# A change to a kernel

A Trainium2 kernel in raw Bass. Each change is traced through the code before it is run; then its result is given, and at the end why.

## The inputs

From the reference program:

~~~python
D_MODEL = 1024
BATCH = 1
SEQ = 512
DEPTH = 2
N_A_LAYERS = DEPTH // 2
N_B_LAYERS = DEPTH - N_A_LAYERS
LRU_WIDTH = D_MODEL * 3 // 2
LRU_BLOCKS = 16
LRU_BLOCK_W = LRU_WIDTH // LRU_BLOCKS
CONV_WIDTH = 4
LRU_C = 8.0
N_Q_HEADS = 16
N_KV_HEADS = 2
GROUP = N_Q_HEADS // N_KV_HEADS
HEAD_DIM = 64
ATT_WIDTH = N_Q_HEADS * HEAD_DIM
WINDOW = 128
BLOCK = 128
EPS = 1e-6
DEPTH_2 = 1
H_NSA = 4
H_DIL = 6
H_SB = 6
DIL_PAIRS = ((128, 1), (512, 4), (2048, 16))
N_DIL_GROUPS = len(DIL_PAIRS)
H_PER_DIL = H_DIL // N_DIL_GROUPS
CMP_LEN = 32
CMP_STRIDE = 16
CMP_HIDDEN = 128
SEL_BLOCK = 64
SEL_TOPK = 16
WIN_NSA = 512
Q_BLOCK = 128
D_FF = 4 * D_MODEL
N_SOFTMAX_HEADS = H_NSA + H_DIL
RMS_EPS = 1e-6
NEG_INF = -1e30
FORCE_BONUS = 1e4
NSA_Q_W = H_NSA * HEAD_DIM
NSA_KV_W = 6 * HEAD_DIM
NSA_GATE_W = 3 * H_NSA
DIL_W = 3 * H_DIL * HEAD_DIM
SB_W = 3 * H_SB * HEAD_DIM
D_PROJ = NSA_Q_W + NSA_KV_W + NSA_GATE_W + DIL_W + SB_W
D_CAT = (H_NSA + H_PER_DIL + H_SB) * HEAD_DIM
def setup_inputs(seed=0):
    out = dict(first_inputs(seed))
    for name, value in second_inputs(seed + 1).items():
        if name != "x":
            out[name + "_2"] = value
    return out
def setup_inputs(seed=0):
    import zlib
    import numpy as np
    out = dict(_drawn_inputs(seed))
    spreads = {}
    factors = {'a_norm_g': 4.885,
     'a_gate_r_b': 8.0,
     'a_gate_i_b': 8.0,
     'kv_norm_g': 8.0,
     'k_norm_g': 8.0,
     'b_norm_g': 8.0,
     'q_norm_g': 8.0,
     'sinks': 27.627,
     'norm_mix_2': 18.774,
     'norm_mlp_2': 27.88,
     'qk_gain_nsa_2': 40.587,
     'qk_gain_dil_2': 53.004,
     'cmp_pe_2': 24.816}
    for name, (base, spread) in spreads.items():
        noise = np.random.default_rng([zlib.crc32(name.encode()), seed]).standard_normal(out[name].shape)
        drawn = base * np.exp(spread * noise) if base else spread * noise
        out[name] = jnp.asarray(drawn.astype(out[name].dtype))
    for name, factor in factors.items():
        out[name] = (out[name] * factor).astype(out[name].dtype)
    return out
~~~

## The kernel

This version passes the check below. Parts that the changes do not touch are left out, as marked.

~~~python
from contextlib import ExitStack
import numpy as np
import concourse.bass as bass
from concourse import mybir
F32 = mybir.dt.float32
F32R = mybir.dt.float32r
ALU = mybir.AluOpType
ACT = mybir.ActivationFunctionType
AX = mybir.AxisListType
P = 128
D = 1024
S = 512
KD = D // P
TB = S // P
R = 1536
RT = R // P
NG = 4
HD = 64
EPS = 1e-6
BIG = 1e30
UNIT = 1024
RING = 4
GATE_TILES = [(0, 0), (1, 0), (0, 1), (1, 1), (2, 1), (1, 2), (2, 2)]
U_RG = 0
U_WOUT = U_RG + 8 * NG
U_KV = U_WOUT + RT
U_GA = U_KV + 2
U_Q0 = U_GA + 2
U_Q1 = U_Q0 + 4
U_GB = U_Q1 + 4
U_BOUT = U_GB + 6
U_G0 = U_BOUT + 8
U_G1 = U_G0 + 4
U_F0 = U_G1 + 4
U_G2 = U_F0 + 1
U_W1 = U_G2 + 4
U_FA = U_W1 + 4
U_G4 = U_FA + 2
U_FB = U_G4 + 4
U_G3 = U_FB + 2
U_FC = U_G3 + 4
U_OUT2 = U_FC + 2
U_MLP = U_OUT2 + 8
MLP_CHUNKS = 4
UNITS = U_MLP + 16 * MLP_CHUNKS
U_POOL = U_GB
def xb_unit(g, i):
    return U_RG + (i if g == 0 else 6 + 8 * (g - 1) + i)
def gate_unit(g, i):
    return U_RG + (3 + i if g == 0 else 11 + 8 * (g - 1) + i)
def ri_unit(g, r):
    return U_RG + 9 + 8 * g - (3 if g == NG - 1 else 0) + r
def source_unit(u):
    for g in range(NG):
        for i in range(3):
            if u == xb_unit(g, i):
                return U_RG + 8 * g + i
            if u == gate_unit(g, i):
                return U_RG + 8 * g + 3 + i
        for r in range(2):
            if u == ri_unit(g, r):
                return U_RG + 8 * g + 6 + r
    return u
def rg_tile(g, kind, i):
    if kind == "xb":
        return (0 if g == 0 else 6 + 12 * (g - 1)) + i
    if kind == "gate":
        return (3 if g == 0 else 15 + 12 * (g - 1)) + i
    return 9 + 12 * g - (3 if g == NG - 1 else 0) + (3 if kind == "i" else 0) + i
NRG = 9
PC = {}
# ... lines 72 to 76 left out
NPAR = _at
A_P = 0
A_QRAW, A_SQH = 0, 2048
A_VS, A_KT, A_SG = 4096, 8192, 9728
A_OT, A_BIAS, A_TAB = 14208, 15232, 16512
A_SWA = A_BIAS + 768
A_HID, A_KCR, A_KCD = A_BIAS + 1024, A_BIAS + 1088, A_BIAS + 1152
A_RG = A_OT
A_END = A_TAB + 2048
# ... lines 86 to 88 left out
A_LT = 7552
A_ST, A_TMPO = A_BIAS + 512, A_BIAS + 1024
A_HIDT = A_BIAS + 512
A_QRAW1 = A_SG + 2048
A_TANH = 2560
A_YT = (3584, A_BIAS + 256)
A_VD, A_VST, A_VN, A_QN, A_KN = 8576, 10112, 11648, 12160, 13184
T_D0, T_D1, T_D2, T_DC, T_STK, T_CMP = 0, 256, 768, 1280, 1792, 1920
NTAB = 2048
# ... lines 98 to 102 left out
TURN_LAG, OUT_LAG = 5, 6
TAIL = {-1: (0,), 0: (1,), 1: (2,), TURN_LAG - 1: (3,)}
BEGUN = 4
EVAC = {"gate": "D", "G4": "A", "kcT": "A", "F": "D", "G3": "A", "dT": "A"}
F_UNIT = {0: U_F0, 1: U_FA, 4: U_FA + 1, 2: U_FB, 5: U_FB + 1, 3: U_FC, 6: U_FC + 1}
# ... lines 108 to 117 left out
    bank, free, before = {}, {}, {}
# ... lines 119 to 137 left out
def attention_one():
    batches = [dict(kind="swa", head=h, pair=h // 2, half=h % 2, last=h % 2 == 1,
                    turn=h // 2) for h in range(16)]
    groups = [dict(b=h, n=n, w=[128 if n == 0 else 256]) for h in range(16) for n in range(TB)]
    return batches, groups
def attention_two():
    def nsa(p):
        return [dict(kind=kind, head=2 * p + h, x=x, pair=p, half=h, last=(h == 1 and x == 0))
                for h in range(2) for x, kind in ((1, "sel"), (2, "win"), (0, "cmp"))]
    def stick(p):
        return [dict(kind="stick", head=2 * p + h, pair=3 + p, half=h, last=h == 1) for h in range(2)]
# ... lines 149 to 174 left out
def two_block_kernel(nc, x_d, weights_d, params_d, tables_d, swa_d, ident_d, out_d):
    BANK, FREE, BEFORE = plan()
    ctx = ExitStack()
    with ctx:
        def sb(name, shape, dt=F32):
            return ctx.enter_context(nc.sbuf_tensor(name, shape, dt))
        def sem(name):
            return ctx.enter_context(nc.semaphore(name))
        x = sb("x", [P, KD, S])
        raw = sb("raw", [P, RING, UNIT])
        wh = sb("wh", [P, RING, UNIT], F32R)
        wl = sb("wl", [P, RING, UNIT], F32R)
        yh = sb("yh", [P, RT, S], F32R)
        yl = sb("yl", [P, RT, S], F32R)
        xh = sb("xh", [P, KD, S], F32R)
        xl = sb("xl", [P, KD, S], F32R)
# ... lines 191 to 209 left out
        B = [ctx.enter_context(nc.psum_tensor(f"bank{i}", [P, 512], F32)) for i in range(8)]
        def ar(at, *shape):
            n = int(np.prod(shape))
            v = arena[:, at:at + n]
            if len(shape) == 2:
                v = v.rearrange("p (a b) -> p a b", a=shape[0])
            if len(shape) == 3:
                v = v.rearrange("p (a b c) -> p a b c", a=shape[0], b=shape[1])
            return v
        sp = ar(A_RG, 4, NG * 3)
        ub = ar(0, 3, 515)
        xcs, gts = [ar(1545 + 1536 * i, 3, 512) for i in range(2)], [ar(4617 + 1536 * i, 3, 512) for i in range(2)]
        rr, ii, aa, th3 = [ar(7689 + 1536 * i, 3, 512) for i in range(4)]
        XC = (9, 6, 9, 6)
        rg_r, rg_i = [rr] * (NG - 1) + [xcs[NG % 2]], [ii] * (NG - 1) + [ar(0, 3, 512)]
        def channel(g, i, c):
            at = (3 * g + i) * NRG + c
            return par[:, at:at + 1]
        hid, kcr, kcd = ar(A_HID, 2, 32), ar(A_KCR, HD), ar(A_KCD, P)
        tmpo = ar(A_TMPO, TB, HD)
        hidt = ar(A_HIDT, 2, P)
        def head_view(i, n):
            return v4[:, i, 0:TB * n].rearrange("p (t h) -> p t h", t=TB)
        loaded = [sem(f"raw_loaded{i}") for i in range(RING)]
        held = sem("unit_held")
        high_done = sem("high_done")
        split_done = sem("split_done")
        units_done = sem("units_done")
        in_x = [sem(f"in_x{i}") for i in range(4)]
        in_par, in_ident, in_tab = sem("in_par"), sem("in_ident"), sem("in_tab")
        ones_set = sem("ones_set")
        sq_ready = sem("sq_ready")
        sq_added = sem("sq_added")
        ssq_read = sem("ssq_read")
        root_ask, root_done = sem("root_ask"), sem("root_done")
        rx_ready = sem("rx_ready")
        diag_ready = sem("diag_ready")
        rstd_ready = sem("rstd_ready")
        xh_ready = sem("xh_ready")
        xl_ready = sem("xl_ready")
        x_new = sem("x_new")
        dve_step = sem("dve_step")
        pair_high = sem("pair_high")
        rg_high = sem("rg_high")
        xb_evac, gate_evac, xc_ready = sem("xb_evac"), sem("gate_evac"), sem("xc_ready")
        conv_done, xc_high = sem("conv_done"), sem("xc_high")
        sig_done, decay_done, decay_sq = sem("sig_done"), sem("decay_done"), sem("decay_squared")
        var_ready, var_root, y_ready = sem("var_ready"), sem("var_root"), sem("y_ready")
        pe_misc = sem("pe_misc")
        evac_a, evac_d = sem("evac_act"), sem("evac_dve")
        heads_raw = sem("heads_raw")
        heads_summed = sem("heads_summed")
        heads_normed = sem("heads_normed")
        heads_high = sem("heads_high")
        keys_zeroed = sem("keys_zeroed")
        tanh_done = sem("tanh_done")
        heads_split = sem("heads_split")
        lam_ask, lam_done = sem("lam_ask"), sem("lam_done")
        cmp_ready = sem("cmp_ready")
        up_read, up_sq, ff_ready = sem("up_read"), sem("up_squared"), sem("ff_ready")
        down_read = sem("down_read")
        stored = sem("stored")
        FREESEM = {"A": evac_a, "D": evac_d, "X": x_new, "N": ssq_read, "B": rstd_ready}
        att = {}
        for a in (1, 2):
            att[a] = {n: sem(f"{n}{a}") for n in (
                "scores", "read0_", "read1_", "read2_", "soft1", "probs", "pt_ready", "pt_even", "pt_odd",
                "o_done", "fin", "pairT", "pair_done", "esum")}
        block = ctx.enter_context(nc.Block())
        done = {}
        misc = [0]
        def by_misc(key):
            misc[0] += 1
            done[key] = (pe_misc, misc[0])
        by_misc(("ssq", 0))
        by_misc(("rstd", 0))
        for m in range(7):
            by_misc(("wout", m))
        done[("wout", 7)] = (units_done, U_KV)
        for t in range(4):
            done[("kv", t)] = (units_done, U_GA)
            done[("q0", t)] = (units_done, U_Q1)
            done[("q1", t)] = (units_done, U_GB)
            done[("G0", t)] = (units_done, U_G1)
            done[("G1", t)] = (units_done, U_F0)
            done[("G2", t)] = (units_done, U_W1)
        for j in range(8):
            u = U_GA + j if j < 2 else U_GB + j - 2
            done[("gate", j)] = (units_done, u + 1)
            done[("bout", j)] = (units_done, U_BOUT + j + 1)
            done[("out2", j)] = (units_done, U_OUT2 + j + 1)
        for j in range(7):
            done[("F", j)] = (units_done, F_UNIT[j] + 1)
        done[("hid", 0)] = done[("hid", 1)] = (units_done, U_FA)
        for key in ([("ssq", 1), ("rstd", 1), ("kT", 0), ("kT", 1)] + [("qT", j) for j in range(8)]
                    + [("ssq", 2), ("rstd", 2), ("hT", 0)] + [("nT", j) for j in range(4)] + [("kc", 0)]
                    + [key[:2] for key in ITEMS2.values() if key[0] != "F" and key[:2] not in (("G3", 3), ("G4", 3))]
                    + [("ssq", 3), ("rstd", 3)]):
            by_misc(key)
        done[("G3", 3)] = (units_done, U_G3 + 4)
        done[("G4", 3)] = (units_done, U_G4 + 4)
        def wait_done(eng, key):
            eng.wait_ge(*done[key])
        def up_bank(i, first):
            return B[(0, 1, 2, 3, 6, 7, 0, 1)[i] if first else i % 4][:]
        NORM_UNITS = {0: "g_a", 1: "g_b", 2: "g_mix", 3: "g_mlp"}
        @block.sync
        def _(sp_):
            def load(j, ahead, u):
                if ahead is not None:
                    sp_.wait_ge(split_done, ahead)
                sp_.dma_start(raw[:, j, :], weights_d[u].rearrange("a p n -> (a p) n")).then_inc(loaded[j], 16)
            sp_.dma_start(par[:], params_d).then_inc(in_par, 16)
# ... lines 323 to 344 left out
        def _(pool):
            pool.memset(hold[:], 0.0).then_inc(held, 1)
            pool.wait_ge(held, 1)
            def split(u, j, lap, first):
                pool.wait_ge(loaded[j], 16 * lap + 16)
                if not first:
                    pool.wait_ge(units_done, u - RING + 1)
                pool.tensor_tensor(hold[:], hold[:], hold[:], ALU.add).then_inc(held, 1)
                pool.tensor_scalar(wh[:, j, :], raw[:, j, :], 1.0, 1.0, ALU.mult, ALU.mult).then_inc(high_done, 1)
                pool.wait_ge(high_done, u + 1)
                pool.tensor_tensor(wl[:, j, 0:512], raw[:, j, 0:512], wh[:, j, 0:512], ALU.subtract)
                pool.tensor_tensor(wl[:, j, 512:1024], raw[:, j, 512:1024], wh[:, j, 512:1024], ALU.subtract)\
                    .then_inc(split_done, 1)
            def split_units(first, end):
                u = first
                while u < end and (u % RING or u < RING):
                    split(u, u % RING, u // RING, u < RING)
                    u += 1
                if (end - u) // RING > 0:
                    with pool.Fori(u // RING, end // RING) as lap:
                        for j in range(RING):
                            split(RING * lap + j, j, lap, False)
                for u in range(max(u, end // RING * RING), end):
                    split(u, u % RING, u // RING, False)
            def split_pair(p):
                yt = ar(A_YT[p % 2], 512)
                pool.wait_ge(att[1]["pair_done"], p + 1)
                pool.tensor_scalar(yh[:, p, :], yt, 1.0, 1.0, ALU.mult, ALU.mult).then_inc(pair_high, 1)
                pool.wait_ge(pair_high, p + 1)
                pool.tensor_tensor(yl[:, p, :], yt, yh[:, p, :], ALU.subtract).then_inc(y_ready, 1)
            assert U_GB + 6 == U_BOUT and len(ITEMS1) == 4
            done_pairs = 0
            last = U_POOL
            pool.wait_ge(split_done, U_POOL)
            for n, step in enumerate(sorted(ITEMS1)):
                while 8 * done_pairs + 7 + TURN_LAG < step:
# ... lines 381 to 387 left out
        def head_rows(h):
            return slice(HD * (h % 2), HD * (h % 2) + HD)
        def q_part(j, low):
            return (yh, yl)[low][:, j, :]
        def k_part(j, half, low):
            return (yh, yl)[low][:, 8 + 2 * j + half, :]
# ... lines 394 to 401 left out
        LOOK = 3
        def make_attention(a):
# ... lines 404 to 409 left out
            V_LAG = 2 if a == 1 else 1
            VW = HD + 1 if a == 1 else HD
            FIN_LAG = V_LAG + 1
            def strip_read(st):
                return s[f"read{st % 3}_"], st // 3 + 1
# ... lines 415 to 430 left out
            def probs_of(i):
                g = groups[i]
                if batches[g["b"]]["kind"] == "dil":
                    return ar((A_CT1, A_P, A_LT, A_P + 768)[g["n"]], sum(g["w"]))
                return ar(A_P + (A_R1 if i >= moved else 0) + width * (i % 4), width)
            def sums_of(i, w):
                return ar((A_R1 + 2048 if i >= moved else A_LT) + 512 * (i % 2), w)
# ... lines 438 to 492 left out
                def turn(i):
                    g = groups[i]
                    if i == 0 and a == 2:
                        pe.wait_ge(evac_d, FREE[("F", 4)][1])
                    pe.wait_ge(s["probs"], i + 1)
                    col0 = probs_of(i)
                    for c, blocks in g["chunks"]:
                        if c >= 2:
                            pe.wait_ge(s[("pt_even", "pt_odd")[c % 2]], c // 2)
                        for j, (_, col, _, K) in enumerate(blocks):
                            mm = pe.transpose(B[3 + c % 2][0:K, j * P:(j + 1) * P], col0[:, col:col + K], ident[:])
                        mm.then_inc(s["pt_ready"], 1)
# ... lines 505 to 521 left out
                def pair_turn(p):
                    pe.wait_ge(s["fin"], groups[pairs[p]]["b"] + 1)
                    if before7[("pair", p)]:
                        pe.wait_ge(*before7[("pair", p)])
                    for t in range(TB):
                        mm = pe.transpose(B[7][:, t * P:(t + 1) * P], otok[:, p % 2, t, :], ident[:])
                    mm.then_inc(s["pairT"], 1)
# ... lines 529 to 582 left out
                def soft2(i):
                    g = groups[i]
                    if batches[g["b"]]["kind"] != "stick":
                        return
                    act.wait_ge(*strip_read(g["strip0"]))
                    pr = probs_of(i)[:, 0:g["w"][0]]
                    act.activation(pr, pr, ACT.Exp).then_inc(s["probs"], 1)
                def copy_out(i):
                    for c, blocks in groups[i]["chunks"]:
                        if c % 2 == 1 or a == 1:
                            pt_copy(act, c, blocks, lambda o, i_: act.activation(o, i_, ACT.Copy))
# ... lines 594 to 609 left out
            def pt_copy(eng, c, blocks, copy):
                eng.wait_ge(s["pt_ready"], c + 1)
                if c >= slots:
                    eng.wait_ge(s["o_done"], last_of_chunk[c - slots] + 1)
                n, K = len(blocks) * P, blocks[0][3]
                copy(pt[0:K, c % slots, 0:n], B[3 + c % 2][0:K, 0:n]).then_inc(s[("pt_even", "pt_odd")[c % 2]], 1)
            def stick_count(i):
                return sum(1 for g in groups[:i] if batches[g["b"]]["kind"] == "stick")
            def dve_part(dve, link, item):
                def bias_part(at, w):
                    return ar(A_QN + at - 256, w) if at >= 256 else bias[:, at:at + w]
                def make_bias(b):
# ... lines 622 to 683 left out
                def copy_out(i):
                    for c, blocks in groups[i]["chunks"]:
                        if c % 2 == 0 and a == 2:
                            pt_copy(dve, c, blocks, dve.tensor_copy)
# ... lines 688 to 720 left out
                def pair_out(p):
# ... lines 722 to 731 left out
                    else:
                        link(dve.tensor_copy(yh[:, to, :], B[7][:]))
                        dve.tensor_tensor(yl[:, to, :], B[7][:], yh[:, to, :], ALU.subtract).then_inc(s["pair_done"], 1)
                for i in range(-LOOK, ng + OUT_LAG):
                    if 0 <= i + LOOK < ng:
# ... lines 737 to 748 left out
        def slope10(i):
            return float(np.exp2(np.float32(-8.0) * np.float32(i + 1) / np.float32(10)))
# ... lines 751 to 753 left out
        def _(pe):
            def three(out, lh, ll, rh, rl, start, stop):
                pe.matmul(out, lh, rh, start=start, stop=False)
                pe.matmul(out, lh, rl, start=False, stop=False)
                return pe.matmul(out, ll, rh, start=False, stop=stop)
            def tile(w, j, k):
                return w[:, j, k * P:(k + 1) * P]
            def feature_major(u, j, out, ah, al, n=KD, ready=None, ks=None):
                pe.wait_ge(split_done, u + 1)
                for k in ks or range(n):
                    if ready:
                        pe.wait_ge(ready[0], ready[1] + ready[2] * k)
                    mm = three(out, tile(wh, j, k), tile(wl, j, k), ah[:, k, :], al[:, k, :], k == 0, k == n - 1)
                if k == n - 1:
                    mm.then_inc(units_done, 1)
            def free(key):
                if BEFORE[key]:
                    who, value = BEFORE[key]
                    pe.wait_ge(FREESEM[who], value)
            def token_major(u0, units, width, name, ah, al, ready=None):
                per = KD // units
                for u in range(u0, u0 + units):
                    pe.wait_ge(split_done, u + 1)
                    for kk in range(per):
                        k = (u - u0) * per + kk
                        if ready:
                            pe.wait_ge(ready[0], ready[1] + ready[2] * k)
                        cols = slice(kk * (UNIT // per), kk * (UNIT // per) + width)
                        for t in range(TB):
                            if k == 0:
                                free((name, t))
                            ts = slice(t * P, (t + 1) * P)
                            mm = three(B[BANK[(name, t)]][:, 0:width], ah[:, k, ts], al[:, k, ts],
                                       wh[:, u % RING, cols], wl[:, u % RING, cols], k == 0, k == KD - 1)
                    mm.then_inc(units_done, 1)
            def gate_tile(j, ks=None):
                u = done[("gate", j)][1] - 1
                if j < 4:
                    free(("gate", j))
                feature_major(u, u % RING, B[BANK[("gate", j)]][:], xh, xl,
                              ready=(xl_ready, 2 * KD + 1, 1) if j == 0 else None, ks=ks)
            def sum_squares(q, bank):
                pe.wait_ge(sq_added, (KD - 1) * (q + 1))
                for t in range(TB):
                    mm = pe.matmul(bank[:, t:t + 1], ar(A_P, S)[:, t * P:(t + 1) * P], ones[:, 0:1],
                                   start=t == 0, stop=t == TB - 1, skip_group_check=True)
                mm.then_inc(pe_misc, 1)
            def spread_rstd(q, bank):
                pe.wait_ge(diag_ready, q + 1)
                pe.matmul(bank[:], ones[:], ar(A_BIAS, 512), start=True, stop=True).then_inc(pe_misc, 1)
            pe.wait_ge(ones_set, 1)
            def rg_bank(n):
                if n in (6, 7):
                    pe.wait_ge((ssq_read, rstd_ready)[n - 6], 1)
                for g in range(NG):
                    for i in range(3):
                        if n - 8 == rg_tile(g, "xb", i):
                            pe.wait_ge(xb_evac, 3 * g + i + 1)
                        if n - 8 == rg_tile(g, "gate", i):
                            pe.wait_ge(gate_evac, 3 * g + i + 1)
                        if n - 8 == rg_tile(g, "r", i):
                            pe.wait_ge(sig_done, 6 * g + i + 1)
                        if n - 8 == rg_tile(g, "i", i):
                            pe.wait_ge(sig_done, 6 * g + 3 + i + 1)
                return B[n % 8][:]
            def branch_tile(g, i, ks=None):
                u = xb_unit(g, i)
                feature_major(u, u % RING, rg_bank(rg_tile(g, "xb", i)), xh, xl, ready=(xl_ready, 1, 1) if g == 0 else None, ks=ks)
            def rg_gate_tile(g, i):
                u = gate_unit(g, i)
                feature_major(u, u % RING, rg_bank(rg_tile(g, "gate", i)), xh, xl)
            def gate_products(g):
                for r in range(2):
                    u = ri_unit(g, r)
                    pe.wait_ge(split_done, u + 1)
                    for n, (ki, o) in enumerate(GATE_TILES):
                        t = rg_tile(g, "ri"[r], o)
                        first = n == 0 or GATE_TILES[n - 1][1] != o
                        if first:
                            rg_bank(t)
                        if r == 0:
                            pe.wait_ge(xc_ready, 3 * g + ki + 1)
                        mm = three(B[t % 8][:], tile(wh, u % RING, n), tile(wl, u % RING, n), yh[:, XC[g] + ki, :],
                                   yl[:, XC[g] + ki, :], first, n == 6 or GATE_TILES[n + 1][1] != o)
                    mm.then_inc(units_done, 1)
            for ks in (range(0, 4), range(4, 6), range(6, 8)):
                branch_tile(0, 0, ks)
                branch_tile(0, 1, ks)
            sum_squares(0, B[6])
            branch_tile(0, 2)
            spread_rstd(0, B[7])
            for i in range(3):
                rg_gate_tile(0, i)
            for g in range(1, NG):
                for i in range(3):
                    branch_tile(g, i)
                gate_products(g - 1)
                for i in range(3):
                    rg_gate_tile(g, i)
            gate_products(NG - 1)
            pe.wait_ge(gate_evac, 3 * NG)
            for k in range(9):
                u = U_WOUT + k
                pe.wait_ge(split_done, u + 1)
                pe.wait_ge(y_ready, k // 3 + 1)
                for m in range(KD):
                    if k == 0 and m >= 2:
                        pe.wait_ge(sig_done, 6 * NG - 6 + m - 1)
                    mm = three(B[m][:], tile(wh, u % RING, m), tile(wl, u % RING, m), yh[:, k, :], yl[:, k, :], k == 0, False)
                mm.then_inc(units_done, 1)
            pe.wait_ge(split_done, U_WOUT + 12)
            pe.wait_ge(y_ready, NG)
            for m in range(KD):
                for k in range(9, 12):
                    u = U_WOUT + k
                    mm = three(B[m][:], tile(wh, u % RING, m), tile(wl, u % RING, m), yh[:, k, :], yl[:, k, :], False, k == 11)
                    if m == KD - 1:
                        mm.then_inc(units_done, 1)
                if m < KD - 1:
                    mm.then_inc(pe_misc, 1)
            token_major(U_KV, 2, 256, "kv", yh, yl, ready=(xl_ready, KD + 1, 1))
            free(("ssq", 1))
            sum_squares(1, B[BANK[("ssq", 1)]])
            gate_tile(0)
            gate_tile(1)
            free(("rstd", 1))
            spread_rstd(1, B[BANK[("rstd", 1)]])
            token_major(U_Q0, 4, 512, "q0", xh, xl)
            token_major(U_Q1, 4, 512, "q1", xh, xl)
            pe.wait_ge(heads_normed, 1)
# ... lines 884 to 889 left out
            def turn_queries(half):
                qr = ar((A_QRAW, A_QRAW1)[half], TB, 512)
                pe.wait_ge(heads_normed, 2 + half)
                for j in range(4):
                    key = ("qT", 4 * half + j)
                    free(key)
                    for t in range(TB):
                        mm = pe.transpose(B[BANK[key]][:, t * P:(t + 1) * P], qr[:, t, j * P:(j + 1) * P], ident[:])
                    mm.then_inc(pe_misc, 1)
# ... lines 899 to 904 left out
            def output_tile(a, m, ks):
                u, n = ((U_BOUT, KD), (U_OUT2, 6))[a - 1]
                if ks[0] < n - 1:
                    pe.wait_ge(*((y_ready, NG + 7) if a == 1 else (att[2]["pair_done"], 5)))
                if ks[-1] == n - 1:
                    pe.wait_ge(*((y_ready, NG + 8) if a == 1 else (att[2]["pair_done"], 6)))
                feature_major(u + m, (u + m) % RING, B[m][:], yh, yl, n=n, ks=ks)
            ATT1[0](pe, lambda key, ks: gate_tile(key[1], ks), lambda m: output_tile(1, m, range(KD - 1)))
            for m in range(KD):
# ... lines 914 to 922 left out
            def f_tile(j, ks=None):
                u = done[("F", j)][1] - 1
                if j in (0, 1, 4):
                    free(("F", j))
                feature_major(u, u % RING, B[BANK[("F", j)]][:], xh, xl, ks=ks)
# ... lines 928 to 933 left out
            for u in range(U_W1, U_W1 + 4):
                pe.wait_ge(split_done, u + 1)
                for l8 in range(8):
                    l = (u - U_W1) * 8 + l8
                    for c in range(2):
                        rows = slice(HD * c, HD * c + HD)
                        cols = slice(l8 * P, (l8 + 1) * P)
                        mm = three(B[BANK[("hid", c)]][0:32, 0:P], ch[rows, l, :], cl[rows, l, :],
                                   wh[rows, u % RING, cols], wl[rows, u % RING, cols], l == 0, l == 31)
                mm.then_inc(units_done, 1)
            f_tile(1)
            pe.wait_ge(evac_a, FREE[("hid", 1)][1])
# ... lines 946 to 966 left out
            def value_piece(name, t, ks):
                u0 = U_G3 if name == "G3" else U_G4
                ts = slice(t * P, (t + 1) * P)
                for k in ks:
                    u, cols = u0 + k // 2, slice(k % 2 * 512, k % 2 * 512 + 384)
                    if k % 2 == 0:
                        pe.wait_ge(split_done, u + 1)
                    mm = three(B[7][:, 0:384], xh[:, k, ts], xl[:, k, ts], wh[:, u % RING, cols], wl[:, u % RING, cols],
                               k == 0, k == KD - 1)
                    if t == TB - 1 and k % 2 == 1:
                        mm.then_inc(units_done, 1)
                if t < TB - 1 and k == KD - 1:
                    mm.then_inc(pe_misc, 1)
# ... lines 980 to 998 left out
            for m in range(KD):
                output_tile(2, m, range(5 if m < BEGUN else 0, 6))
            def mlp_chunk(c, first, later):
                for i in range(KD):
                    if later:
# ... lines 1004 to 1028 left out
        def _(act):
            roots = [0]
            def gain(name, k):
                return par[:, PC[name] + k:PC[name] + k + 1]
            def root(rows=P, cols=TB):
                roots[0] += 1
                act.wait_ge(root_ask, roots[0])
                act.activation(v4[0:rows, 1, 0:cols], v4[0:rows, 1, 0:cols], ACT.Sqrt).then_inc(root_done, 1)
            def high_and_square(q, k, ready):
                act.wait_ge(*ready)
                act.activation(xh[:, k, :], x[:, k, :], ACT.Copy, scale=gain(NORM_UNITS[q], k)).then_inc(xh_ready, 1)
                act.activation(ar(A_P, KD, S)[:, k, :], x[:, k, :], ACT.Square).then_inc(sq_ready, 1)
            def take_rstd(q, bank):
                wait_done(act, ("rstd", q))
                act.activation(rstd[:], bank[:], ACT.Copy).then_inc(rstd_ready, 1)
            def high_half(u):
                act.wait_ge(loaded[u % RING], 16 * (u // RING) + 16)
                if u >= RING:
                    act.wait_ge(units_done, u - RING + 1)
                act.activation(wh[:, u % RING, :], raw[:, u % RING, :], ACT.Copy).then_inc(high_done, 1)
            act.preload_act_table_set("exp_and_others")
            act.wait_ge(in_par, 16)
# ... lines 1051 to 1061 left out
            def conv_high(g, i):
                act.wait_ge(conv_done, 3 * g + i + 1)
                act.activation(yh[:, XC[g] + i, :], xcs[g % 2][:, i, :], ACT.Copy).then_inc(xc_high, 1)
            def sigmoid(g, r):
                if r == 0 and 0 < g < NG - 1:
                    act.wait_ge(y_ready, g)
                act.wait_ge(units_done, ri_unit(g, r) + 1)
                for o in range(3):
                    act.activation((rg_r, rg_i)[r][g][:, o, :], B[rg_tile(g, "ri"[r], o) % 8][:], ACT.Sigmoid,
                                   bias=channel(g, o, 5 + r)).then_inc(sig_done, 1)
            def decay(g):
                act.wait_ge(gate_evac, 3 * g + 3)
                act.activation(gts[g % 2][:], gts[g % 2][:], ACT.Silu)
                act.wait_ge(sig_done, 6 * g + 3)
                if g == NG - 1:
                    act.wait_ge(y_ready, g)
                for o in range(3):
                    act.activation(aa[:, o, :], rg_r[g][:, o, :], ACT.Exp, scale=channel(g, o, 7))
                    e = act.activation(th3[:, o, :], rg_r[g][:, o, :], ACT.Tanh, scale=channel(g, o, 8))
                e.then_inc(decay_done, 1)
                act.wait_ge(decay_done, g + 1)
                act.activation(rr[:], aa[:], ACT.Square).then_inc(decay_sq, 1)
            def variance_root(g):
                act.wait_ge(var_ready, g + 1)
                act.activation(th3[:], th3[:], ACT.Sqrt).then_inc(var_root, 1)
# ... lines 1087 to 1121 left out
            for m in range(KD):
                act.wait_ge(x_new, m + 1)
                act.activation(yh[:, m, :], x[:, m, :], ACT.Copy, scale=gain("g_kv", m)).then_inc(xh_ready, 1)
                if m == KD - 1:
                    high_half(U_KV + 1)
# ... lines 1127 to 1152 left out
            qr, sqh = ar(A_QRAW, TB, 512), ar(A_SQH, TB, 512)
            def raw_heads(name, cols, dst, sq, summed=None, extra=None):
                if summed:
                    act.wait_ge(heads_summed, summed)
                for t in range(TB):
                    wait_done(act, (name, t))
                    bk = B[BANK[(name, t)]]
                    act.activation(dst[:, t, :], bk[:, 0:cols], ACT.Copy)
                    if extra:
                        extra(t, bk)
                    e = act.activation(sq[:, t, :], bk[:, 0:cols], ACT.Square)
                    e.then_inc(evac_a, 1)
            def turned(key, dst, scale):
                wait_done(act, key)
                act.activation(dst, B[BANK[key]][:], ACT.Copy, scale=scale).then_inc(evac_a, 1)
            raw_heads("q0", 512, qr, sqh)
            root(P, TB * 8)
            raw_heads("q1", 512, ar(A_QRAW1, TB, 512), sqh, summed=1)
            def high_part(key, dst, rows, scale):
                act.activation(dst[rows, :], B[BANK[key]][rows, :], ACT.Copy, scale=scale[rows, :]).then_inc(heads_high, 1)
            for j in range(2):
                wait_done(act, ("kT", j))
# ... lines 1175 to 1232 left out
            sq2 = ar(A_P + 5120, 2, 512)
            def mlp_chunk(c, first):
                for i in range(KD):
                    if first and i == 0:
                        take_rstd(3, B[5])
                    act.wait_ge(up_read, KD * c + i + 1)
                    if not first or i >= 2:
                        act.wait_ge(ff_ready, KD * c + i - 1)
                    act.activation(sq2[:, i % 2, :], up[:, i % 2, :], ACT.Square)
                    act.activation(yh[:, i, :], up[:, i % 2, :], ACT.Square).then_inc(up_sq, 1)
            mlp_chunk(0, True)
            with act.Fori(1, MLP_CHUNKS) as c:
                mlp_chunk(c, False)
        @block.vector
        def _(dve):
            steps = [0]
            asks = [0]
            def link(ins):
                steps[0] += 1
                ins.then_inc(dve_step, 1)
                dve.wait_ge(dve_step, steps[0])
            def gain(name, k):
                return par[:, PC[name] + k:PC[name] + k + 1]
            def rsqrt(rows, cols, y):
                v, r, t = (v4[0:rows, i, 0:cols] for i in range(3))
                dve.reciprocal(r, v).then_inc(root_ask, 1)
                asks[0] += 1
                dve.wait_ge(root_done, asks[0])
                link(dve.tensor_tensor(t, v, r, ALU.mult))
                link(dve.tensor_tensor(t, t, r, ALU.mult))
                link(dve.tensor_scalar(t, t, -0.5, 1.5, ALU.mult, ALU.add))
                return dve.tensor_tensor(y, r, t, ALU.mult)
            def low_part(k, dh, dl, name, high_count):
                dve.wait_ge(xh_ready, high_count)
                dve.scalar_tensor_tensor(out=dl[:, k, :], in0=x[:, k, :], scalar=gain(name, k), in1=dh[:, k, :],
                                         op0=ALU.mult, op1=ALU.subtract).then_inc(xl_ready, 1)
            def add_square(q, k):
                if k > 0:
                    sq = ar(A_P, KD, S)
                    dve.wait_ge(sq_ready, KD * q + k + 1)
                    dve.tensor_tensor(sq[:, 0, :], sq[:, 0, :], sq[:, k, :], ALU.add).then_inc(sq_added, 1)
                    dve.wait_ge(sq_added, (KD - 1) * q + k)
            def token_norm(q, bank):
                wait_done(dve, ("ssq", q))
                dve.tensor_scalar(v4[:, 0, 0:TB], bank[:, 0:TB], 1.0 / D, EPS, ALU.mult, ALU.add).then_inc(ssq_read, 1)
                dve.wait_ge(ssq_read, q + 1)
                rsqrt(P, TB, rx[:]).then_inc(rx_ready, 1)
                dve.wait_ge(rx_ready, q + 1)
                diag = ar(A_BIAS, TB, P)
                for t in range(TB):
                    d_ = dve.tensor_scalar(diag[:, t, :], ident[:], rx[:, t:t + 1], None, ALU.mult)
                d_.then_inc(diag_ready, 1)
# ... lines 1285 to 1288 left out
            def low_half(u):
                dve.wait_ge(high_done, u + 1)
                dve.tensor_tensor(wl[:, u % RING, :], raw[:, u % RING, :], wh[:, u % RING, :], ALU.subtract)\
                   .then_inc(split_done, 1)
            low_half(0)
            for k in range(0, KD, 2):
# ... lines 1295 to 1327 left out
            def conv(g, i):
                t, xc = 3 * g + i, xcs[g % 2]
                dve.wait_ge(units_done, xb_unit(g, i) + 1)
                dve.tensor_tensor(ub[:, i, 3:515], B[rg_tile(g, "xb", i) % 8][:], rstd[:], ALU.mult).then_inc(xb_evac, 1)
                dve.wait_ge(xb_evac, t + 1)
                link(dve.tensor_scalar(xc[:, i, :], ub[:, i, 0:512], channel(g, i, 0), channel(g, i, 4), ALU.mult, ALU.add))
                for j in range(1, 4):
                    e = dve.scalar_tensor_tensor(out=xc[:, i, :], in0=ub[:, i, j:j + 512], scalar=channel(g, i, j),
                                                 in1=xc[:, i, :], op0=ALU.mult, op1=ALU.add)
                    if j < 3:
                        link(e)
                e.then_inc(conv_done, 1)
            def conv_low(g, i):
                dve.wait_ge(xc_high, 3 * g + i + 1)
                dve.tensor_tensor(yl[:, XC[g] + i, :], xcs[g % 2][:, i, :], yh[:, XC[g] + i, :], ALU.subtract).then_inc(xc_ready, 1)
            def gate_out(g, i):
                dve.wait_ge(units_done, gate_unit(g, i) + 1)
                dve.tensor_tensor(gts[g % 2][:, i, :], B[rg_tile(g, "gate", i) % 8][:], rstd[:], ALU.mult).then_inc(gate_evac, 1)
            def gated_input(g):
                dve.wait_ge(sig_done, 6 * g + 6)
                link(dve.tensor_tensor(rg_i[g][:], rg_i[g][:], xcs[g % 2][:], ALU.mult))
            def variance(g):
                dve.wait_ge(decay_sq, g + 1)
                dve.scalar_tensor_tensor(out=th3[:], in0=rr[:], scalar=1.0, in1=th3[:], op0=ALU.add, op1=ALU.mult)\
                   .then_inc(var_ready, 1)
            def recurrence(g):
                dve.wait_ge(var_root, g + 1)
                link(dve.tensor_tensor(rg_i[g][:], rg_i[g][:], th3[:], ALU.mult))
                for i in range(3):
                    e = dve.tensor_tensor_scan(rr[:, i, :], aa[:, i, :], rg_i[g][:, i, :], 0.0, ALU.mult, ALU.add)
                link(e)
            def gated_output(g):
                link(dve.tensor_tensor(rr[:], rr[:], gts[g % 2][:], ALU.mult))
                if g == 2:
                    dve.wait_ge(units_done, ri_unit(NG - 1, 1) + 1)
                dve.tensor_scalar(yh[:, 3 * g:3 * g + 3, :], rr[:], 1.0, None, ALU.mult).then_inc(rg_high, 1)
            def output_low(g):
                dve.wait_ge(rg_high, g + 1)
                dve.tensor_tensor(yl[:, 3 * g:3 * g + 3, :], rr[:], yh[:, 3 * g:3 * g + 3, :], ALU.subtract).then_inc(y_ready, 1)
            dve.wait_ge(rstd_ready, 1)
            low_half(4)
# ... lines 1369 to 1442 left out
            def head_scales(n):
                v = head_view(0, n)
                link(dve.tensor_tensor(rx2[:], rx[:], rx[:], ALU.mult))
                link(dve.tensor_tensor(v, v, rx2[:].unsqueeze(2).to_broadcast([P, TB, n]), ALU.mult))
                link(dve.tensor_scalar(v4[:, 0, 0:TB * n], v4[:, 0, 0:TB * n], 1.0 / HD, EPS, ALU.mult, ALU.add))
                link(rsqrt(P, TB * n, v4[:, 1, 0:TB * n]))
                link(dve.tensor_tensor(head_view(2, n), head_view(1, n), rx[:].unsqueeze(2).to_broadcast([P, TB, n]),
                                       ALU.mult))
# ... lines 1451 to 1469 left out
            def gate_tile(j):
                wait_done(dve, ("gate", j))
                dve.scalar_tensor_tensor(out=sg[:, j, :], in0=B[BANK[("gate", j)]][:], scalar=0.5, in1=rstd[:],
                                         op0=ALU.mult, op1=ALU.mult).then_inc(evac_d, 1)
# ... lines 1474 to 1481 left out
            def norm_queries(half):
                qr = ar((A_QRAW, A_QRAW1)[half], TB, 512)
                dve.wait_ge(evac_a, FREE[(f"q{half}", TB - 1)][1])
                dve.tensor_reduce(head_view(0, 8), sqh[:].rearrange("p t (h d) -> p t h d", d=HD), AX.X, ALU.add)\
                   .then_inc(heads_summed, 1)
                dve.wait_ge(heads_summed, half + 1)
                head_scales(8)
                rq = head_view(2, 8)
                for t in range(TB):
                    q4 = qr[:, t, :].rearrange("p (h d) -> p h d", d=HD)
                    e = dve.tensor_tensor(q4, q4, rq[:, t, 0:8].unsqueeze(2).to_broadcast([P, 8, HD]), ALU.mult)
                e.then_inc(heads_normed, 1)
            def low_part_of(key, count, dst, high, rows, scale):
                dve.wait_ge(heads_high, count)
                return dve.scalar_tensor_tensor(out=dst[rows, :], in0=B[BANK[key]][rows, :], scalar=scale[rows, :],
                                                in1=high[rows, :], op0=ALU.mult, op1=ALU.subtract)
            def low_queries(js):
                for j in js:
                    low_part_of(("qT", j), 5 + j, q_part(j, 1), q_part(j, 0), slice(0, P), hsc[:, 0:1]).then_inc(evac_d, 1)
            norm_queries(0)
            for j in range(2):
# ... lines 1503 to 1521 left out
            sqg = ar(A_SQG, TB, 384)
            def sum_heads(name, at, count):
                dve.wait_ge(evac_a, FREE[(name, TB - 1)][1])
                dve.tensor_reduce(head_view(0, 18)[:, :, at:at + 6], sqg[:].rearrange("p t (h d) -> p t h d", d=HD), AX.X, ALU.add)\
                   .then_inc(heads_summed, 1)
                dve.wait_ge(heads_summed, count)
# ... lines 1528 to 1542 left out
            link(dve.tensor_copy(yh[:, 0:2, :], rc))
            dve.tensor_tensor(yl[:, 0:2, :], rc, yh[:, 0:2, :], ALU.subtract).then_inc(cmp_ready, 1)
            sum_heads("G2", 12, 5)
            head_scales(18)
# ... lines 1547 to 1557 left out
            def split_f(j):
                wait_done(dve, ("F", j))
                dve.scalar_tensor_tensor(out=st, in0=B[BANK[("F", j)]][:], scalar=HD ** -0.5 if j < 4 else 1.0,
                                         in1=rstd[:], op0=ALU.mult, op1=ALU.mult).then_inc(evac_d, 1)
                dve.wait_ge(evac_d, FREE[("F", j)][1])
                link(dve.tensor_copy(yh[:, 5 + j, :], st))
                dve.tensor_tensor(yl[:, 5 + j, :], st, yh[:, 5 + j, :], ALU.subtract).then_inc(heads_split, 1)
                dve.wait_ge(heads_split, {1: 1, 4: 2, 2: 3, 5: 4, 3: 5, 6: 6}[j])
            wait_done(dve, ("hT", 0))
# ... lines 1567 to 1574 left out
            def item(key):
                name, j = key
                if name == "F":
                    split_f(j)
# ... lines 1579 to 1587 left out
            dve.wait_ge(rstd_ready, 4)
            def mlp_chunk(c, first):
                def relu(i):
                    dve.wait_ge(units_done, U_MLP + 16 * c + i + 1)
                    if not first or i >= 2:
                        dve.wait_ge(up_sq, KD * c + i - 1)
                    dve.scalar_tensor_tensor(out=up[:, i % 2, :], in0=up_bank(i, first), scalar=0.0, in1=rstd[:],
                                             op0=ALU.max, op1=ALU.mult).then_inc(up_read, 1)
                def low(i):
                    dve.wait_ge(up_sq, KD * c + i + 1)
                    dve.tensor_tensor(yl[:, i, :], sq2[:, i % 2, :], yh[:, i, :], ALU.subtract).then_inc(ff_ready, 1)
                for i in range(KD):
                    relu(i)
                    low(i)
                for m in range(KD):
                    dve.wait_ge(units_done, U_MLP + 16 * c + 8 + m + 1)
                    dve.tensor_tensor(x[:, m, :], B[4 + m % 4][:], x[:, m, :], ALU.add).then_inc(down_read, 1)
            mlp_chunk(0, True)
            with dve.Fori(1, MLP_CHUNKS) as c:
                mlp_chunk(c, False)
def _tables():
    FAR = 1e33
    i = np.arange(P)[:, None]
    def dist(cols, first, ok):
        d = (first + i - np.arange(cols)[None, :]).astype(np.float64)
        return np.where(ok(d), d, FAR)
# ... lines 1614 to 1624 left out
def _feature_units(w):
    k, m = w.shape[0] // P, w.shape[1] // P
    u = w.reshape(k, P, m, P).transpose(2, 1, 0, 3).reshape(m, P, k * P)
    return np.pad(u, ((0, 0), (0, 0), (0, UNIT - k * P)))
def _token_units(w, units):
    cols = UNIT * units // KD
    w = np.pad(w, ((0, 0), (0, cols - w.shape[1])))
    return w.reshape(units, KD // units, P, cols).transpose(0, 2, 1, 3).reshape(units, P, UNIT)
def _gate_unit(blocks):
    full = np.zeros((3 * P, 3 * P), np.float32)
    n = blocks.shape[1]
    for b in range(blocks.shape[0]):
        full[b * n:(b + 1) * n, b * n:(b + 1) * n] = blocks[b]
    unit = np.zeros((1, P, 8, P), np.float32)
    for t, (i, o) in enumerate(GATE_TILES):
        unit[0, :, t] = full[i * P:(i + 1) * P, o * P:(o + 1) * P]
    return unit.reshape(1, P, UNIT)
def kernel(**inputs):
# ... lines 1643 to 1674 left out
    cols = [rg.reshape(NRG, RT, P).transpose(2, 1, 0).reshape(P, RT * NRG)]
# ... lines 1676 to 1690 left out
    args = [nc.dram_tensor(n, v.shape, mybir.dt.from_np(v.dtype), kind="ExternalInput").ap() for n, v in arrays.items()]
    out = nc.dram_tensor("out_fm", (P, KD, S), F32, kind="ExternalOutput").ap()
# ... lines 1693 to 1697 left out
~~~

## The check

Each version is built for the chip and then run in the instruction-level simulator with its race detector on. The run must end, and the outputs must be finite and agree with the reference within bounds. A version can fail by a data race, a semaphore race, a deadlock, NaN or inf, wrong values, a read of memory that it has not written, or a refusal by the build. The simulator fills memory that was never written with NaN and refuses most reads of bytes that still belong to an earlier tile.

## Change 1, to the kernel above

~~~diff
--- before.py
+++ after.py
@@ -21,6 +21,7 @@
 UNIT = 1024
 RING = 4
 GATE_TILES = [(0, 0), (1, 0), (0, 1), (1, 1), (2, 1), (1, 2), (2, 2)]
+GATE_EDGES = (((1, 0), (0, 1)), ((2, 1), (1, 2)))
 U_RG = 0
 U_WOUT = U_RG + 8 * NG
 U_KV = U_WOUT + RT
@@ -823,18 +824,27 @@
                 u = gate_unit(g, i)
                 feature_major(u, u % RING, rg_bank(rg_tile(g, "gate", i)), xh, xl)
             def gate_products(g):
+                def operands(r, at, rows):
+                    u, (ki, _) = ri_unit(g, r), at
+                    n, cols = GATE_TILES.index(at), XC[g] + ki
+                    wt = [w[rows, u % RING, n * P:(n + 1) * P] for w in (wh, wl)]
+                    xt = [y[rows, cols, :] for y in (yh, yl)]
+                    return [(wt[0], xt[0]), (wt[0], xt[1]), (wt[1], xt[0])]
                 for r in range(2):
-                    u = ri_unit(g, r)
-                    pe.wait_ge(split_done, u + 1)
-                    for n, (ki, o) in enumerate(GATE_TILES):
-                        t = rg_tile(g, "ri"[r], o)
-                        first = n == 0 or GATE_TILES[n - 1][1] != o
-                        if first:
-                            rg_bank(t)
+                    pe.wait_ge(split_done, ri_unit(g, r) + 1)
+                    for i in range(3):
+                        out = rg_bank(rg_tile(g, "ri"[r], i))
                         if r == 0:
-                            pe.wait_ge(xc_ready, 3 * g + ki + 1)
-                        mm = three(B[t % 8][:], tile(wh, u % RING, n), tile(wl, u % RING, n), yh[:, XC[g] + ki, :],
-                                   yl[:, XC[g] + ki, :], first, n == 6 or GATE_TILES[n + 1][1] != o)
+                            pe.wait_ge(xc_ready, 3 * g + i + 1)
+                        for t, (w, y) in enumerate(operands(r, (i, i), slice(0, P))):
+                            pe.matmul(out, w, y, start=t == 0, stop=False)
+                for r in range(2):
+                    for e, (upper, lower) in enumerate(GATE_EDGES):
+                        sides = zip(operands(r, upper, slice(0, HD)), operands(r, lower, slice(HD, P)))
+                        for t, ((wu, yu), (wd, yd)) in enumerate(sides):
+                            last = t == 2
+                            pe.matmul(B[rg_tile(g, "ri"[r], upper[1]) % 8][:], wu, yu, start=False, stop=last)
+                            mm = pe.matmul(B[rg_tile(g, "ri"[r], lower[1]) % 8][:], wd, yd, start=False, stop=last and e == 1)
                     mm.then_inc(units_done, 1)
             for ks in (range(0, 4), range(4, 6), range(6, 8)):
                 branch_tile(0, 0, ks)
~~~

### Trace

1. Hunks in order.
 - Hunk 1 adds `GATE_EDGES`, two pairs of off-diagonal tile keys. It is host data only.
 - Hunk 2 rewrites `gate_products(g)`. It reads `wh`, `wl` in the ring slots of `ri_unit(g, 0)` and `ri_unit(g, 1)`, and `yh`, `yl` at columns `XC[g] + ki`. It writes the six banks `rg_tile(g, "r"/"i", o) % 8`. It waits on `split_done`, on `xc_ready`, and through `rg_bank` on the evacuation semaphores. It increments `units_done` once per `r`. Off-diagonal products now use 64 partitions, rows 0:64 or 64:128. The diagonals of both `r` come before any edge.

2. Does a half tile keep every nonzero weight? `_gate_unit` places blocks of `LRU_BLOCK_W` = 1536 / 16 = 96, four per 384-wide group.
 - Block 1 spans 96..191. Tile (1, 0) then holds local rows 0..63, and tile (0, 1) holds local rows 96..127.
 - Block 2 spans 192..287. Tile (2, 1) holds local rows 0..31, and tile (1, 2) holds local rows 64..127.
 - `upper` keys (1, 0) and (2, 1) get `slice(0, HD)`; `lower` keys (0, 1) and (1, 2) get `slice(HD, P)`. Every dropped row is zero, so the sums are unchanged.

3. Are operands paired as before? `three` issued (lh, rh), (lh, rl), (ll, rh). `operands` returns (wh, yh), (wh, yl), (wl, yh), with `n = GATE_TILES.index(at)` choosing the same 128 columns that `tile(wh, j, n)` chose. Weight and moving slices start on the same partition, 0 or 64. The `hid` loop does the same with `ch[rows, l, :]` and `wh[rows, ...]`. Shapes are [64, 128] and [64, 512], with output [128, 512] in one bank. These operands are legal.

4. Flags per bank, for one `r`:
 - bank o=0: the diagonal starts; the edge e=0 `upper` has `stop=last`.
 - bank o=1: the diagonal starts; e=0 `lower` has `last and e == 1` = False; e=1 `upper` stops.
 - bank o=2: the diagonal starts; e=1 `lower` stops.
 Six groups are open at once, but each is in its own bank, so no start clears another group's bits. Each bank has exactly one start and one stop.

5. Bank reuse for g=0: r tiles are 9, 10, 11 (banks 1, 2, 3), and i tiles are 12, 13, 14 (banks 4, 5, 6). `rg_bank(14)` looks at tile 6, which is `xb` (1, 0), and waits `xb_evac >= 4`. Formerly this wait came after r=0's `units_done`; now it comes before. Could it close a cycle? `conv(1, 0)` waits only `units_done >= xb_unit(1, 0) + 1`, already issued by `branch_tile(1, 0)`. A cycle would need the vector engine to run something requiring r=0's `units_done`, for instance through `sig_done` of group 0, ahead of `conv(1, 0)`. `gated_input(0)` requires `sig_done` 6, hence r=1, hence the same `xb_evac` even before the change. The call sites of `variance(0)` are in the lines left out (1369 to 1442), so nothing is claimed from them.

6. Middle trip g=1: r tiles are 21..23, i tiles 24..26. The i tiles wait for 16, 17 (`gate` (1, 1), (1, 2)) and 18 (`xb` (2, 0)). `decay(1)` already waits `gate_evac >= 6` before touching `rg_r`, so the gate waits add no new circle through `decay(1)`. Last trip g=3: r tiles are 42..44 and i tiles 45..47. They wait for tiles 34..36 and 37..39, that is `sig_done` of group 2 and `gate` (3, 0). `decay(3)` again needs all the `gate_evac`. No circle appears here.

7. Ring: is the second weight unit available before the first is released? For g=0 the units are 9 and 10. `high_half(10)` waits `units_done >= 7`, and the PE has finished unit 8 before `gate_products(0)`. Both can be resident. `units_done` still rises r=0 first, because `mm.then_inc(units_done, 1)` sits inside the second `for r`. The r=0 increment comes on a matmul after all r=0 matmuls, and PE matmuls complete in program order. `sigmoid(0, 0)` then reads banks 1..3 while the PE writes only banks 4..6.

8. `xc_ready`: the r=0 diagonals wait `3 * g + i + 1` for i = 0, 1, 2, so all three columns are ready before any edge reads `XC[g] + ki`. `gated_output(2)` overwrites `yh[:, 6:9]` only after `units_done >= ri_unit(3, 1) + 1`, which still follows the last edge read of g=3.

9. Do PE writes conflict with one another now that the array is split by rows? A 64-row product at partition 0 and one at partition 64 occupy different row groups. In the Trainium skill, the PSUM page states that TensorE writes from different row tiles into one bank and quadrant at the same time are a collision that software must prevent, and the TensorE page states that matmuls in different row groups run concurrently, about 4 ns apart. Issue order is therefore not enough here. For g=0, r=0 the order is:
 - e=0: U to bank 1, L to bank 2, three times;
 - e=1: U to bank 2, L to bank 3, three times.
 Inside one `e` neighbours always target different banks.

10. At the border of e=0 and e=1, the third L writes bank 2 from rows 64..127: `pe.matmul(B[rg_tile(g, "ri"[r], lower[1]) % 8][:], wd, yd, ...)` with `lower[1]` = 1. The very next matmul is U of e=1, on rows 0..63, with `upper[1]` = 1, so it is also bank 2, all 128 partitions, 512 columns. Is there a wait between them? None is printed in the edge loop, and no semaphore is attached to that L. The next U has only to find row groups 0..1 free, and these are released by the earlier U, which began before the last L. The tail of L and the head of U can thus write bank 2 together, both accumulating there.

11. Does this also happen elsewhere in the block? From r=0 to r=1, L writes bank 3 and U writes bank 4, which differ. The diagonal to edge step goes from a full 128-row product to a half, sharing row groups. After the last L, `rg_gate_tile` uses all rows. So step 10's pair is the only one, twice per group, eight times in all. The `hid` loop alternates halves too, but indexes its bank by `c`, giving each row half its own key.

12. Weighing: the mathematics, the flags, the ring counts and the visible waits hold. The one fault on the printed lines is the unguarded pair of step 10, two row tiles writing one bank back to back; it would be met in the first `gate_products(0)`. How far the detector follows row tiles is not shown. The forecast is a PSUM bank conflict, a data race, with a pass as the strong alternative.

Verdict before the run: it fails with a data race (chance of passing: 45 in 100).

### Result

The version failed with a data race.

~~~text
PsumBankConflict: PSUM bank conflict (core 0): PE WRITE(bank2) and the earlier PE WRITE(bank2) both use PSUM bank 2, partitions 0-31, and nothing orders them: the earlier instruction is PE instruction #245 and engine PE is only synchronized with PE instructions through #173. PSUM collision: two Tensor Engine matmuls from different row tiles (stationary operands at SBUF partitions 64 and 0, tiling mode 64x128) write the same PSUM bank quadrant (partitions 0-127 and 0-127) without ordering. The PE array runs different row tiles of one tiling mode concurrently; on trn2 this is NRT error 1004 (PSUM_COLLISION) at 4 or more fp32 columns per matmul and silently wrong sums at 1-2 columns.
Prior Instruction I-674 :  PE Matmult out=[dt.float32@bank2_set:[[512, 128], [1, 512]]] in=[dt.float32r@yh_set+397824:[[6144, 64], [1, 512]], dt.float32r@wl_set+263424:[[4096, 64], [1, 128]]] start_tensor_calc=False stop_tensor_calc=False tile_size=(64, 128) tile_position=(64, 0) 
Current Instruction I-675 :  PE Matmult out=[dt.float32@bank2_set:[[512, 128], [1, 512]]] in=[dt.float32r@yh_set+5632:[[6144, 64], [1, 512]], dt.float32r@wh_set+1536:[[4096, 64], [1, 128]]] start_tensor_calc=False stop_tensor_calc=False tile_size=(64, 128) tile_position=(0, 0) 
~~~

## Trying a fix

Step 10 found this: I-674 is the third `lower` product of e=0, rows 64:128, and I-675 the first `upper` product of e=1, rows 0:64, both on bank2. Since bank o=1 needs both halves, the repair here makes PE wait for I-674's completion; queue order is insufficient.

~~~diff
--- before.py
+++ after.py
@@ -258,4 +258,5 @@
         var_ready, var_root, y_ready = sem("var_ready"), sem("var_root"), sem("y_ready")
         pe_misc = sem("pe_misc")
+        edge_done = sem("edge_done")
         evac_a, evac_d = sem("evac_act"), sem("evac_dve")
         heads_raw = sem("heads_raw")
@@ -841,4 +842,7 @@
                 for r in range(2):
                     for e, (upper, lower) in enumerate(GATE_EDGES):
+                        if e == 1:
+                            mm.then_inc(edge_done, 1)
+                            pe.wait_ge(edge_done, 2 * g + r + 1)
                         sides = zip(operands(r, upper, slice(0, HD)), operands(r, lower, slice(HD, P)))
                         for t, ((wu, yu), (wd, yd)) in enumerate(sides):
~~~

The increment sits on the last `lower` matmul of e=0, and the target `2 * g + r + 1` rises from 1 to 8, one per increment, so no wait can starve. Banks o=0 and o=2 take edges from one half only, and later groups reach a bank after its evacuation. The remaining risk is a deadlock or bank order in later groups through left-out vector lines; the failing run had already passed group 0's `rg_bank` waits. Chance of passing: 88 in 100.

The patched version passed the check.

The run confirms that the wait of PE on `edge_done` orders the two halves in bank o=1 for all four groups and both `r`, and that no fault lay hidden behind the first; the patched version was not run on a chip. The patch cures the fault. It gives up the overlap across the border of e=0 and e=1, while the half tiles and their pairing inside each `e` remain.

## Why change 1 failed

The deciding rule is in the message and on the Trainium skill's PSUM page: different row tiles of one tiling mode may not write one PSUM bank and quadrant at the same time, and software must order them. Before the change `gate_products` used 128-row products only, so no two row tiles existed there.

A chip would be harmed: the page and the message give error 1004 at 4 or more columns, and these have 512 (not run on a chip).

The trace in hindsight. Steps 9 and 10 decided it: step 10 names the exact instruction pair of the message. One slip in step 11: "After the last L, `rg_gate_tile` uses all rows" is untrue for g=3, where `pe.wait_ge(gate_evac, 3 * NG)` and the `U_WOUT` products follow; those use all rows too, so its conclusion stands. Its count of eight adjacent pairs holds: two `r` times four `g`.

The result settles step 12's doubt whether the detector follows row tiles. Step 5 left the call sites of `variance(0)` open, in left-out lines; the patched version keeps the diagonals of both `r` first, and that run ended.

To carry over. When full-row matmuls are split into row tiles, list the bank and the quadrants that each product writes, and compare products of different row tiles, neighbours or not, across loop borders too. Where two of them, in one tiling mode, write one bank and quadrant, the first must have completed before the second starts, for instance by a completion wait as here, since issue order alone is not enough.
